# A change to a kernel

A Trainium2 kernel in raw Bass. Each change is traced through the code before it is run; then its result is given, and at the end why.

## The inputs

From the reference program:

~~~python
D_MODEL = 1024
BATCH = 1
SEQ = 256
DEPTH = 1
D_MIX = D_MODEL
C_CONV = D_MIX // 4
C_POOL = D_MIX // 4
C_ATTN = D_MIX - C_CONV - C_POOL
DIFF_HEADS = 4
DIFF_HEAD_DIM = C_ATTN // (2 * DIFF_HEADS)
CONV_WIDTH = 31
POOL_WINDOWS = (2, 4, 8, 16)
POOL_GROUP = C_POOL // len(POOL_WINDOWS)
N_IN = 2 * C_CONV + C_POOL + 3 * C_ATTN
N_EXPERT_GROUPS = 4
EXPERTS_PER_GROUP = 4
N_EXPERTS = N_EXPERT_GROUPS * EXPERTS_PER_GROUP
D_EXPERT = D_MODEL // 4
MOE_TOP_K = 2
ATTN_BLOCK = 128
NORM_EPS = 1e-6
CTX_LEN = 256
GRID_W = 64
CHUNK = 64
EPS = 1e-6
HG_DK = 128
HG_HEADS = D_MODEL // HG_DK
HG_DV = D_MODEL // HG_HEADS
HG_FDIM = HG_HEADS * HG_DK
HG_VDIM = HG_HEADS * HG_DV
ML_HEADS = 4
ML_DV = D_MODEL // ML_HEADS
ML_DK = ML_DV // 2
ML_QKDIM = ML_HEADS * ML_DK
ML_VDIM = ML_HEADS * ML_DV
CONV_W = 5
N_GROUPS = 4
EXPERTS_PER_GROUP_2 = 8
N_EXPERTS_2 = N_GROUPS * EXPERTS_PER_GROUP_2
TOP_K = 2
D_EXPERT_2 = 512
SEG_OFFSETS = tuple(int(o) for o in np.cumsum(SEG_SIZES))
def setup_inputs(seed=0):
    out = dict(first_inputs(seed))
    for name, value in second_inputs(seed + 1).items():
        if name != "x":
            out[name + "_2"] = value
    return out
def setup_inputs(seed=0):
    import zlib
    import numpy as np
    out = dict(_drawn_inputs(seed))
    spreads = {}
    factors = {'conv_b': 4.044,
     'conv_ln_g': 4.606,
     'conv_ln_b': 6.299,
     'conv_pw_b': 3.904,
     'pool_scale': 3.928,
     'q_norm_g': 4.39,
     'k_norm_g': 4.476,
     'router_g_b': 23.919,
     'router_e_b': 8.0,
     'ctx_2': 3.545,
     'b_ada_2': 3.578,
     'norm1_g_2': 8.0,
     'norm2_g_2': 5.136,
     'hg_lb_logits_2': 8.0,
     'hg_norm_g_2': 8.0,
     'ml_conv_b_2': 200.0,
     'ml_norm_g_2': 64.0,
     'b_group_2': 8.0,
     'b_router_2': 27.067,
     'final_norm_g_2': 22.105,
     'ml_conv_w_2': 3.903}
    for name, (base, spread) in spreads.items():
        noise = np.random.default_rng([zlib.crc32(name.encode()), seed]).standard_normal(out[name].shape)
        drawn = base * np.exp(spread * noise) if base else spread * noise
        out[name] = jnp.asarray(drawn.astype(out[name].dtype))
    for name, factor in factors.items():
        out[name] = (out[name] * factor).astype(out[name].dtype)
    return out
~~~

## The kernel

This version passes the check below. Parts that the changes do not touch are left out, as marked.

~~~python
import math
from contextlib import ExitStack
import numpy as np
import concourse.bass as bass
from concourse import mybir
from concourse.alu_op_type import AluOpType as ALU
F32 = mybir.dt.float32
I32 = mybir.dt.int32
U8 = mybir.dt.uint8
ACT = mybir.ActivationFunctionType
AX = mybir.AxisListType.X
P = 128
D = 1024
KD = D // P
T = 256
NT = T // P
EPS = 1e-6
C_CONV, CONV_W = 256, 31
WINDOWS = (2, 4, 8, 16)
PADP = max(WINDOWS)
HA, DH = 4, 64
LAM_INIT = 0.8 - 0.6 * math.exp(0.0)
GRID_W = 64
GRID_R = T // GRID_W
HG = 8
HB = 4
MLH, MLV = 4, 256
MLC = 5
LEVELS = [1 << n for n in range(7)]
FWD, BWD = 0, 1
LAT, CTX = 0, 1
NG = 4
E1, F1 = 4, 256
E2, F2 = 8, 512
BIG = 1e6
NEG = -1e30
RING = 4
SLOT = KD * 512
O_Q, O_FF, O_FB, O_HI, O_HG = 0, 1024, 2048, 3072, 4096
O_MQ, O_MK, O_MV, O_IF = 5120, 5632, 6144, 7168
O_MG, O_GA, O_GB = 7184, 8208, 9232
class Layout:
    def __init__(self):
        self.at, self.n = {}, 0
    def add(self, name, width):
        self.at[name] = (self.n, width)
        self.n += width
def cols_layout():
    lay = Layout()
    for name, width in [
        ("ident", P), ("ones", P), ("ones64", P), ("before", P), ("iota", P), ("iota8", 8),
        ("alibi", HA * T), ("inv_count", 2 * T), ("mask_f", P), ("mask_b", P),
        ("attn_norm_g", 8), ("ffn_norm_g", 8), ("norm1_g", 8), ("norm2_g", 8),
# ... lines 54 to 60 left out
def rows_layout():
    lay = Layout()
    for name, width in [("r1_b", NG + NG * E1), ("r2_b", NG + NG * E2), ("lambdas", 4 * DH), ("final_g", D)]:
        lay.add(name, width)
    return lay
COLS, ROWS = cols_layout(), rows_layout()
class Counter:
    def __init__(self, sem):
        self.sem, self.total, self.rel, self.loop = sem, 0, 0, None
    def bump(self, n):
        if self.loop is None:
            self.total += n
            return Mark(self, None, self.total)
        self.rel += n
        return Mark(self, self.loop, self.rel)
class Loop:
    def __init__(self, turns):
        self.turns, self.base, self.per = turns, {}, {}
class Mark:
    def __init__(self, counter, loop, k, back=0):
        self.counter, self.loop, self.k, self.back = counter, loop, k, back
    def last_turn(self):
        return Mark(self.counter, self.loop, self.k, 1)
    def value(self, loop, i):
        if self.loop is None:
            return self.k
        base, per = self.loop.base[self.counter], self.loop.per[self.counter]
        if self.loop is not loop:
            return base + (self.loop.turns - 1) * per + self.k
        least = base + self.k - self.back * per
        assert least > 0
        return i * per + least
class Later:
    def set(self, mark):
        self.mark, self.counter = mark, mark.counter
        return mark
    def value(self, loop, i):
        return self.mark.last_turn().value(loop, i)
class Later2:
    def set(self, mark):
        self.mark, self.counter = mark, mark.counter
        return mark
    def value(self, loop, i):
        return self.mark.value(loop, i)
class Queue:
    def __init__(self, prog, sem):
        self.prog, self.counter, self.items = prog, Counter(sem), []
        self.tail, self.ahead_part = [], False
    def do(self, fn, counter=None, n=1):
        c = counter or self.counter
        mark = c.bump(n)
        if self.ahead_part:
            self.prog.skipped[c] = self.prog.skipped.get(c, 0) + n
        self.put(lambda e, lp, i: (fn(e, i) if lp else fn(e)).then_inc(c.sem, n))
        return mark
    def put(self, item):
        self.items.append(item)
        if not self.ahead_part:
            self.tail.append(item)
    def step(self, fn):
        m = self.do(fn)
        self.wait(m)
        return m
    def wait(self, *marks):
        for m in marks:
            if m is None:
                continue
            if isinstance(m, (list, tuple)):
                self.wait(*m)
                continue
            self.put(lambda e, lp, i, m=m: e.wait_ge(m.counter.sem, m.value(lp, i)))
    def run(self, e):
        for item in self.items:
            if isinstance(item, tuple):
                loop, body, tail = item
                with e.Fori(0, loop.turns - (tail is not None)) as i:
                    for f in body:
                        f(e, loop, i)
                for f in tail or ():
                    f(e, loop, loop.turns - 1)
            else:
                item(e, None, None)
class Program:
    def __init__(self, nc, ctx):
        self.nc, self.ctx = nc, ctx
        self.pe, self.v, self.a, self.g, self.s = (
            Queue(self, self.sem(n)) for n in ("pe_done", "vector_done", "scalar_done", "gpsimd_done", "sync_done"))
        self.queues = [self.pe, self.v, self.a, self.g, self.s]
        self.counters = [q.counter for q in self.queues]
    def sem(self, name):
        return self.ctx.enter_context(self.nc.semaphore(name))
    def new_counter(self, name):
        c = Counter(self.sem(name))
        self.counters.append(c)
        return c
    def loop(self, turns, body):
        lp = Loop(turns)
        self.skipped = {}
        saved = [q.items for q in self.queues]
        for q in self.queues:
            q.items, q.tail = [], []
        for c in self.counters:
            lp.base[c], c.loop, c.rel = c.total, lp, 0
        body()
        for c in self.counters:
            lp.per[c] = c.rel
            c.total += turns * c.rel - self.skipped.get(c, 0)
            c.loop = None
        for q, before in zip(self.queues, saved):
            q.ahead_part = False
            if q.items:
                before.append((lp, q.items, q.tail if q is self.s else None))
            q.items, q.tail = before, []
def build(nc, d, y_out, dbg=None):
    ctx = ExitStack()
    with ctx:
        prog = Program(nc, ctx)
        pe, v, a, g, s = prog.pe, prog.v, prog.a, prog.g, prog.s
        def sb(name, width, dt=F32):
            return ctx.enter_context(nc.sbuf_tensor(name, [P, width], dt))[:, :]
        banks = [ctx.enter_context(nc.psum_tensor(f"bank{i}", [P, 512], F32))[:, :] for i in range(8)]
        cols = sb("cols", COLS.n)
        rows = sb("rows", ROWS.n)
        level_mask = sb("level_mask", 15 * P, U8)
        pick_row = sb("pick_row", 8 * P)
        x = sb("x", NT * D)
        small = sb("small", 512)
        w_route = [sb("w_route1", KD * (NG + NG * E1)), sb("w_route2", KD * (NG + NG * E2))]
        zone = sb("zone", 53000 - RING * SLOT - COLS.n - ROWS.n - 480 - 8 * P - NT * D - 512 - KD * (2 * NG + NG * (E1 + E2)) - 64)
        ring = [sb(f"ring{i}", SLOT) for i in range(RING)]
        slot_in = [prog.new_counter(f"slot_in{i}") for i in range(RING)]
        params_in = prog.new_counter("params_in")
        mask_in = prog.new_counter("mask_in")
        x_in = prog.new_counter("x_in")
        out_done = prog.new_counter("out_done")
        def C(name, i=0, n=1):
            o, _ = COLS.at[name]
            return cols[:, o + i:o + i + n]
        def Call(name):
            o, w = COLS.at[name]
            return cols[:, o:o + w]
        def R(name):
            o, w = ROWS.at[name]
            return rows[:, o:o + w]
        ident, ones = Call("ident"), Call("ones")
        class Zone:
            def __init__(self):
                self.n = 0
            def take(self, width):
                o = self.n
                self.n += width
                assert self.n <= zone.shape[1], (self.n, zone.shape)
                return zone[:, o:o + width]
        def join():
            marks = [Mark(q.counter, None, q.counter.total) for q in (pe, v, a, g) if q.counter.total]
            for q in (pe, v, a, g, s):
                q.wait([m for m in marks if m.counter is not q.counter])
        class Stream:
            def __init__(self):
                self.n = 0
                self.released = [None] * RING
            def load(self, *parts):
                k = self.n % RING
                self.n += 1
                s.wait(self.released[k])
                for dst, src in parts:
                    m = s.do(lambda e, dst=dst, src=src: e.dma_start(dst(ring[k]), src), slot_in[k], 16)
                return k, m
            def release(self, k, mark):
                self.released[k] = mark
        stream = Stream()
        def as_k(n, k=KD):
            return lambda slot: slot[:, 0:k * n].rearrange("p (k n) -> p k n", k=k)
        def column_chunk(w, c0, n=512):
            k, m = stream.load((as_k(n), w[:, c0:c0 + n].rearrange("(k p) n -> p k n", p=P)))
            return k, m, as_k(n)(ring[k])
        s.do(lambda e: e.dma_start(x.rearrange("p (t n) -> p t n", t=NT), d["x"][0].rearrange("(t p) n -> p t n", p=P)), x_in, 16)
        m_x = s.do(lambda e: e.dma_start(cols, d["cols"]), x_in, 16)
        z = Zone()
# ... lines 240 to 244 left out
        m_zero = [g.do(lambda e: e.memset(wpool, 0.0))]
        s.do(lambda e: e.dma_start(rows, d["rows"].broadcast_to([P, ROWS.n])), params_in, 16)
        mask_f32 = zone[:, zone.shape[1] - 15 * P:]
        m_mask = s.do(lambda e: e.dma_start(mask_f32, d["masks"]), mask_in, 16)
        s.do(lambda e: e.dma_start(pick_row[0:36, :], d["pick"]), params_in, 16)
        s.do(lambda e: e.dma_start(wp1, d["conv_pw_w"][0].rearrange("(k p) n -> p k n", p=P)), params_in, 16)
        for w_r, names, ne in ((w_route[0], ("router_g_w", "router_e_w"), E1), (w_route[1], ("w_group_2", "w_router_2"), E2)):
            wv = w_r.rearrange("p (k n) -> p k n", k=KD)
            for nm, lo, hi in ((names[0], 0, NG), (names[1], NG, NG + NG * ne)):
                s.do(lambda e, nm=nm, wv=wv, lo=lo, hi=hi: e.dma_start(wv[:, :, lo:hi], d[nm][0].rearrange("(k p) n -> p k n", p=P)), params_in, 16)
        s.wait(m_zero)
        for gi in range(4):
            o = 64 * (gi % 2)
            m_params = s.do(lambda e, gi=gi, o=o: e.dma_start(wpool[o:o + 64, gi // 2, o:o + 64], d["pool_w"][0, gi]), params_in, 16)
        chunk0 += [column_chunk(d["w_in"][0], 1024), column_chunk(d["w_in"][0], 1536, 256)]
        for q in (v, a, pe, g):
            q.wait(m_x)
        g.wait(m_mask)
        m_mask8 = g.do(lambda e: e.tensor_copy(level_mask, mask_f32))
        def rstd_of(src, dst, scale, after=()):
            v.wait(after)
            m = v.do(lambda e: e.tensor_scalar(dst, src, scale, EPS, ALU.mult, ALU.add))
            a.wait(m)
            m = a.do(lambda e: e.activation(dst, dst, ACT.Sqrt))
            v.wait(m)
            return v.step(lambda e: e.reciprocal(dst, dst))
        def norm_tokens(src, dst, stat, after=()):
            a.wait(after)
            for t in range(NT):
                m = a.do(lambda e, t=t: e.activation(dst[:, t * D:(t + 1) * D], src[:, t * D:(t + 1) * D], ACT.Square, accum_out=stat[:, t:t + 1]))
            rstd_of(stat[:, 0:NT], stat[:, 0:NT], 1.0 / D, m)
            out = []
            for t in range(NT):
                out.append(v.do(lambda e, t=t: e.tensor_scalar(dst[:, t * D:(t + 1) * D], src[:, t * D:(t + 1) * D], stat[:, t:t + 1], None, ALU.mult)))
            return out
        def to_channels(src, dst, scale, shift, after, free):
            pe.wait(after)
            out = []
            free = list(free)
# ... lines 284 to 302 left out
        def next_bank():
            turn[0] += 1
            return turn[0] % 2
        def project(chunk, j, rhs, n, b):
            pe.wait(bank_free[b])
            w = chunk[2]
            def fn(e):
                for k in range(KD):
                    m = e.matmul(banks[b][:, 0:n], w[:, k, j * P:(j + 1) * P], rhs(k), start=(k == 0), stop=(k == KD - 1))
                return m
            return pe.do(fn)
        def project_tokens(chunk, lhsT, n, b, bias=None, c0=0):
            pe.wait(bank_free[b])
            w = chunk[2]
            def fn(e):
                for k in range(KD):
                    m = e.matmul(banks[b][:, 0:n], lhsT(k), w[:, k, c0:c0 + n], start=(k == 0), stop=(k == KD - 1 and bias is None))
                if bias is not None:
                    m = e.matmul(banks[b][:, 0:n], ones[0:1, :], bias, start=False, stop=True)
                return m
            return pe.do(fn)
        def first_block():
# ... lines 325 to 331 left out
            U = T + CONV_W - 1
# ... lines 333 to 404 left out
                    def mm(e, i, k=k):
                        for kk in range(KD):
                            r = e.matmul(banks[k % 2][0:2, :], cc[:, kk, :], as_k(512)(ring[at_slot[k]])[:, kk, :], start=(kk == 0), stop=(kk == KD - 1))
                        return r
# ... lines 409 to 433 left out
            for n, win in enumerate(WINDOWS):
# ... lines 435 to 439 left out
                src = dst
            v.wait(Mark(v.counter, None, v.counter.total))
            m_dd = v.do(lambda e: e.tensor_tensor(dd, dd, pin[:, :, PADP:end], ALU.subtract))
            sq = z.take(8 * T).rearrange("p (j t) -> p j t", j=8)
# ... lines 444 to 489 left out
                def mm(e, h=h, blk=blk, nk=nk, b=b):
                    for mp in range(2):
                        o = 64 * mp
                        r = e.matmul(banks[b + mp][:, 0:nk], qk[o:o + 64, h, blk * P:(blk + 1) * P], qk[o:o + 64, 4 + h, 0:nk], start=True, stop=True)
                    return r
# ... lines 495 to 523 left out
                def mm(e, h=h, blk=blk, ob=ob, at=at):
                    o = (h % 2) * T + blk * P
                    for kt in range(blk + 1):
                        r = e.matmul(banks[ob][:, o:o + P], vv[:, kt, h * P:(h + 1) * P], at[:, kt * P:(kt + 1) * P], start=(kt == 0), stop=(kt == blk))
                    return r
# ... lines 529 to 556 left out
            def sum_channels(src, b):
                def mm(e):
                    for j in range(2):
                        r = e.matmul(banks[b][:, 0:T], ones, src[:, j, :], start=(j == 0), stop=(j == 1))
                    return r
                return pe.do(mm)
# ... lines 563 to 579 left out
            for j in range(2):
                b = 4 + j
                pe.wait(bank_free[b])
                def mm(e, j=j, b=b):
                    for k in range(2):
                        r = e.matmul(banks[b][:, 0:T], wp1[:, k, j * P:(j + 1) * P], yc[:, k, :], start=(k == 0), stop=(k == 1))
                    return r
                m = pe.do(mm)
                a.wait(m)
                bank_free[b] = a.do(lambda e, j=j, b=b: e.activation(mixT[:, j, :], banks[b][:, 0:T], ACT.Identity, bias=C("conv_pw_b", j)))
            m_conv = bank_free[b]
            mcol = small[:, 256:352].rearrange("p (n c) -> p n c", c=2)
            pe.wait(m_ada, bank_free[0])
            def mm(e):
                for n in range(48):
                    r = e.matmul(banks[0][:, 2 * n:2 * n + 2], ada[0:2, n * P:(n + 1) * P], ident[0:2, 0:2], start=True, stop=True)
                return r
# ... lines 597 to 599 left out
            v.step(lambda e: e.tensor_tensor(mcol, banks[0][:, 0:96].rearrange("p (n c) -> p n c", c=2), bada, ALU.add))
            bank_free[0] = Mark(v.counter, None, v.counter.total)
            scl1, scl2 = small[:, 352:368].rearrange("p (k c) -> p k c", c=2), small[:, 368:376]
            n1 = Call("norm1_g").rearrange("p (k o) -> p k o", o=1).to_broadcast([P, 8, 2])
            v.do(lambda e: e.scalar_tensor_tensor(scl1, mcol[:, 8:16, :], 1.0, n1, ALU.add, ALU.mult))
            m_mod = v.do(lambda e: e.scalar_tensor_tensor(scl2, mcol[:, 32:40, 0], 1.0, Call("norm2_g"), ALU.add, ALU.mult))
            pe.wait(m_att, m_pool, m_conv)
            m_x1 = []
            for nb in range(2):
                c = column_chunk(d["w_out"][0], nb * 512)
                pe.wait(c[1])
                for t in range(NT):
                    b = 2 * (nb % 2) + t
                    m = project_tokens(c, lambda k, t=t: mixT[:, k, t * P:(t + 1) * P], 512, b)
                    v.wait(m)
                    xs = x[:, t * D + nb * 512:t * D + (nb + 1) * 512]
                    bank_free[b] = v.do(lambda e, xs=xs, b=b: e.tensor_tensor(xs, xs, banks[b], ALU.add))
                    m_x1.append(bank_free[b])
                stream.release(c[0], m)
            join()
            assert z.n <= zone.shape[1] - 15 * P
            return mcol, scl1, scl2
        mcol, scl1, scl2 = first_block()
        if dbg is not None and dbg[0] == "x1":
            finish_debug(prog, nc, d, x, dbg, [m_x1], params_in)
            return emit(prog, nc, ctx)
        def moe(ne, nf, wr, bias, wg, wu, wd, scale, shift, acc, after):
            ft = nf // P
            nr = NG + NG * ne
            z = Zone()
            hx = z.take(NT * D)
            hg = z.take(NG * KD * P)
            gates_bc = z.take(NG * ne * P)
            selT = z.take(NG * T)
            hcur, gcur, scur = z.take(KD * P), z.take(ne * P), z.take(T)
            act = [z.take(ft * P) for _ in range(2)]
            sil = [z.take(ft * P) for _ in range(2)]
            ysb = z.take(D)
            slotid = z.take(NT * NG).rearrange("p (t g) -> p t g", t=NT)
            gates = z.take(NT * NG * ne).rearrange("p (t g e) -> p t g e", t=NT, g=NG)
            over = z.take(2)
            keep = z.n
            hr = z.take(KD * T).rearrange("p (k t) -> p k t", k=KD)
            lg = z.take(NT * nr).rearrange("p (t n) -> p t n", t=NT)
            oh = z.take(NT * NG).rearrange("p (t g) -> p t g", t=NT)
            tmp = z.take(NT * NG * ne)
            le = z.take(NT * ne).rearrange("p (t e) -> p t e", t=NT)
            l2 = z.take(NT * ne).rearrange("p (t e) -> p t e", t=NT)
            oh1 = z.take(NT * ne).rearrange("p (t e) -> p t e", t=NT)
            oh2 = z.take(NT * ne).rearrange("p (t e) -> p t e", t=NT)
            one = z.take(16 * NT).rearrange("p (n t) -> p n t", t=NT)
            z.n = keep
            sel = z.take(NT * NG * P).rearrange("p (t g s) -> p t g s", t=NT, g=NG)
            wsel = z.take(NT * ne * P).rearrange("p (t n) -> p t n", t=NT)
            stat = small[:, 0:8]
            m_n = norm_tokens(x, hx, stat, after)
            m_h = to_channels(hx, lambda k: hr[:, k, :], scale, shift, m_n, [None, None])
            pe.wait(m_h)
            wv = wr.rearrange("p (k n) -> p k n", k=KD)
            for t in range(NT):
                def mm(e, t=t):
                    for k in range(KD):
                        r = e.matmul(banks[0][:, t * nr:(t + 1) * nr], hr[:, k, t * P:(t + 1) * P], wv[:, k, :], start=(k == 0), stop=(k == KD - 1))
                    return r
                m = pe.do(mm)
            v.wait(m)
            bb = bias.unsqueeze(1).to_broadcast([P, NT, nr])
            v.step(lambda e: e.tensor_tensor(lg, banks[0][:, 0:NT * nr].rearrange("p (t n) -> p t n", t=NT), bb, ALU.add))
            def bc(col, n):
                return one[:, col, :].unsqueeze(2).to_broadcast([P, NT, n])
            def first_of_max(src, n, out, cm, ci):
                io = Call("iota")[:, 0:n].unsqueeze(1).to_broadcast([P, NT, n])
                v.step(lambda e: e.tensor_reduce(one[:, cm, :], src, AX, ALU.max))
                v.step(lambda e: e.tensor_tensor(out, src, bc(cm, n), ALU.is_lt))
                v.step(lambda e: e.scalar_tensor_tensor(out, out, BIG, io, ALU.mult, ALU.add))
                v.step(lambda e: e.tensor_reduce(one[:, ci, :], out, AX, ALU.min))
                v.step(lambda e: e.tensor_tensor(out, io, bc(ci, n), ALU.is_equal))
            lgg = lg[:, :, 0:NG]
            first_of_max(lgg, NG, oh, 0, 1)
            v.step(lambda e: e.tensor_tensor(tmp[:, 0:NT * NG].rearrange("p (t g) -> p t g", t=NT), lgg, bc(0, NG), ALU.subtract))
            m_d = Mark(v.counter, None, v.counter.total)
            a.wait(m_d)
            m = a.do(lambda e: e.activation(tmp[:, 0:NT * NG], tmp[:, 0:NT * NG], ACT.Exp))
# ... lines 683 to 708 left out
            def mm(e):
                e.matmul(banks[1][:, 0:NG], Call("before"), oh[:, 0, :], start=True, stop=True)
                e.matmul(banks[1][:, NG:2 * NG], Call("before"), oh[:, 1, :], start=True, stop=False)
                e.matmul(banks[1][:, NG:2 * NG], ones, oh[:, 0, :], start=False, stop=True)
                e.matmul(banks[1][:, 2 * NG:3 * NG], ones, oh[:, 0, :], start=True, stop=False)
                return e.matmul(banks[1][:, 2 * NG:3 * NG], ones, oh[:, 1, :], start=False, stop=True)
# ... lines 715 to 720 left out
            m_over = v.step(lambda e: e.tensor_copy(over[:, 0:1].bitcast(I32), over[:, 1:2]))
            def prepare(start):
                if start:
                    v.step(lambda e: e.tensor_scalar(slotid, slotid, -float(start), None, ALU.add))
                for t in range(NT):
                    for gi in range(NG):
                        m = v.do(lambda e, t=t, gi=gi: e.tensor_scalar(sel[:, t, gi, :], Call("iota"), slotid[:, t, gi:gi + 1], None, ALU.is_equal))
                v.wait(m)
                pe.wait(m)
                f = [None] * 4
                m_out = []
                for gi in range(NG):
                    for half in range(2):
                        b = half
                        def mm(e, gi=gi, half=half, b=b):
                            for kk in range(4):
                                k = half * 4 + kk
                                for t in range(NT):
                                    r = e.matmul(banks[b][:, kk * P:(kk + 1) * P], hx[:, t * D + k * P:t * D + (k + 1) * P], sel[:, t, gi, :], start=(t == 0), stop=(t == NT - 1))
                            return r
                        pe.wait(f[b])
                        m = pe.do(mm)
                        q = a if half else v
                        q.wait(m)
                        for kk in range(4):
                            k = half * 4 + kk
                            dst = hg[:, gi * D + k * P:gi * D + (k + 1) * P]
                            src = banks[b][:, kk * P:(kk + 1) * P]
                            sc_, sh_ = scale(k), None if shift is None else shift(k)
                            if q is v:
                                m = v.do(lambda e, dst=dst, src=src, sc_=sc_, sh_=sh_: e.tensor_scalar(dst, src, sc_, sh_, ALU.mult, *([] if sh_ is None else [ALU.add])))
                            else:
                                m = a.do(lambda e, dst=dst, src=src, sc_=sc_, sh_=sh_: e.activation(dst, src, ACT.Identity, bias=0.0 if sh_ is None else sh_, scale=sc_))
                        f[b] = m
                        m_out.append(m)
                    for t in range(NT):
                        if gi or t:
                            v.wait(m_w)
                        m = v.do(lambda e, t=t, gi=gi: e.tensor_tensor(wsel[:, t, :].rearrange("p (e s) -> p e s", e=ne), sel[:, t, gi, :].unsqueeze(1).to_broadcast([P, ne, P]), gates[:, t, gi, :].unsqueeze(2).to_broadcast([P, ne, P]), ALU.mult))
                        m_w = m if t == 0 and gi == 0 else m_w
                    pe.wait(m)
                    for nb in range(ne * P // 512):
                        b = 2 + nb
                        def mm(e, nb=nb, b=b):
                            for t in range(NT):
                                r = e.matmul(banks[b], ones, wsel[:, t, nb * 512:(nb + 1) * 512], start=(t == 0), stop=(t == NT - 1))
                            return r
                        pe.wait(f[b])
                        m_w = pe.do(mm)
                        a.wait(m_w)
                        o = gi * ne * P + nb * 512
                        f[b] = a.do(lambda e, o=o, b=b: e.activation(gates_bc[:, o:o + 512], banks[b], ACT.Copy))
                    m_out.append(f[b])
                for gp in range(NG // 2):
                    b = 4 + gp
                    for gi in range(2):
                        for t in range(NT):
                            m = pe.do(lambda e, gi=gi, t=t, gp=gp, b=b: e.transpose(banks[b][:, gi * T + t * P:gi * T + (t + 1) * P], sel[:, t, 2 * gp + gi, :], ident))
                    a.wait(m)
                    m_out.append(a.do(lambda e, gp=gp, b=b: e.activation(selT[:, gp * 2 * T:(gp + 1) * 2 * T], banks[b], ACT.Copy)))
                return m_out
            pack = 2 if nf == F1 else 1
            def sources(ex):
                return (wg[bass.ds(ex, 1)].rearrange("o (k p) f -> p (o k) f", p=P), wu[bass.ds(ex, 1)].rearrange("o (k p) f -> p (o k) f", p=P),
                        wd[bass.ds(ex, 1)].rearrange("o (k p) n -> p (o k) n", p=P))
            half_a = lambda slot: slot[:, 0:KD * nf].rearrange("p (k n) -> p k n", k=KD)
            half_b = lambda slot: slot[:, KD * nf:2 * KD * nf].rearrange("p (k n) -> p k n", k=KD)
            down_a = lambda slot: slot[:, 0:ft * D].rearrange("p (k n) -> p k n", k=ft)
            down_b = lambda slot: slot[:, ft * D:2 * ft * D].rearrange("p (k n) -> p k n", k=ft)
# ... lines 790 to 802 left out
                        plan.append(("g", ex, [(half_a, 0, ex)]))
                        plan.append(("u", ex, [(half_a, 1, ex)]))
                    if ex > 0:
                        plan.append(("d", ex - 1, [(down_a, 2, ex - 1)]))
            assert len(plan) % RING == 0
            base = stream.n
            def load_chunk(j, turn_of):
                k = (base + j) % RING
                for view, which, ex in plan[j][2]:
                    def go(e, i=None, view=view, which=which, ex=ex, k=k):
                        t0 = turn_of(i)
                        return e.dma_start(view(ring[k]), sources(t0 * nx + ex)[which])
                    m = s.do(go, slot_in[k], 16)
                return m
            def groups(m_ready):
                for k in range(RING):
                    s.wait(stream.released[(base + k) % RING])
                    load_chunk(k, lambda i: 0)
                for q in (pe, v, a, g):
                    q.wait(m_ready)
                def turn():
                    ahead = [Later() for _ in range(RING)]
                    loaded = ahead + [None] * (len(plan) - RING)
                    released = [None] * len(plan)
                    rel = [Later2() for _ in plan]
                    for j in range(RING, len(plan)):
                        s.wait(rel[j - RING])
                        loaded[j] = load_chunk(j, lambda i: i)
                    s.ahead_part = True
                    for j in range(RING):
                        s.wait(rel[len(plan) - RING + j])
# ... lines 834 to 871 left out
                            def mm(e, i, bk=bk, w=w):
                                for f_ in range(ft):
                                    for k in range(KD):
                                        r = e.matmul(bk[:, f_ * P:(f_ + 1) * P], w[:, k, f_ * P:(f_ + 1) * P], hcur[:, k * P:(k + 1) * P], start=(k == 0), stop=(k == KD - 1))
                                return r
# ... lines 877 to 904 left out
                        def mm(e, i):
                            for f_ in range(ft):
                                for nb in range(2):
                                    r = e.matmul(banks[4 + nb], act[p2][:, f_ * P:(f_ + 1) * P], w[:, f_, nb * 512:(nb + 1) * 512],
                                                 start=(el == 0 and f_ == 0), stop=(el == ne - 1 and f_ == ft - 1))
                            return r
# ... lines 911 to 917 left out
                    def scatter(gl):
# ... lines 919 to 926 left out
                        for n, (t, nb) in enumerate([(t, nb) for t in range(NT) for nb in range(2)]):
# ... lines 928 to 931 left out
                            v.wait(m)
                            av = acc[:, t * D + nb * 512:t * D + (nb + 1) * 512]
                            v.wait(state.get(("acc", t, nb)) or prev_acc[t * 2 + nb])
                            m = v.do(lambda e, i, av=av, b=b: e.tensor_tensor(av, av, banks[b], ALU.add))
                            state["add", n] = m
                            state["acc", t, nb] = m
                            if gl == groups_per_turn - 1:
                                prev_acc[t * 2 + nb].set(m)
# ... lines 940 to 944 left out
                    for what, ex, _ in plan:
                        if what in ("u", "gu"):
                            gate_up(ex)
                        if what == "d":
                            down(ex)
                            if pack == 2:
                                down(ex + 1)
                    for k in range(RING):
                        stream.released[(base + k) % RING] = rel[len(plan) - RING + k].mark
                prog.loop(turns, turn)
            m_ready = prepare(0)
            groups(m_ready)
        moe(E1, F1, w_route[0], R("r1_b"), d["w_gate"][0], d["w_up"][0], d["w_down"][0],
            lambda k: C("ffn_norm_g", k), None, x, [])
        join()
        if dbg is not None and dbg[0] == "x2":
            finish_debug(prog, nc, d, x, dbg, [m_x1], params_in)
            return emit(prog, nc, ctx)
        w2 = d["w_in_2"][0]
        for i_ in range(8):
            bank_free[i_] = None
        z = Zone()
        hT = z.take(KD * 2 * T).rearrange("p (k t) -> p k t", k=KD)
        yaT = z.take(KD * T).rearrange("p (k t) -> p k t", k=KD)
        brow = z.take(2048)
        w_if = z.take(KD * P).rearrange("p (k n) -> p k n", k=KD)
        keep_gla = z.n
        cx, xn, cn = z.take(NT * D), z.take(NT * D), z.take(NT * D)
        w16 = z.take(KD * 16).rearrange("p (k n) -> p k n", k=KD)
        s.do(lambda e: e.dma_start(cx.rearrange("p (t n) -> p t n", t=NT), d["ctx_2"][0].rearrange("(t p) n -> p t n", p=P)), params_in, 16)
        s.do(lambda e: e.dma_start(brow[0:1, 0:1024], d["b_in_2"][0:1, O_HI:O_HI + 1024]), params_in, 16)
        s.do(lambda e: e.dma_start(brow[0:1, 1024:2048], d["b_in_2"][0:1, O_MV:O_MV + 1024]), params_in, 16)
        m_small = s.do(lambda e: e.dma_start(w16, w2[:, O_IF:O_IF + 16].rearrange("(k p) n -> p k n", p=P)), params_in, 16)
        m = g.do(lambda e: e.memset(w_if, 0.0))
        g.wait(m, m_small)
# ... lines 980 to 997 left out
        def gated_linear_attention():
# ... lines 999 to 1004 left out
            AT = z.take(HB * 4 * T).rearrange("p (h s t) -> p h s t", h=HB, s=4)
            SL = HB * T
# ... lines 1007 to 1062 left out
                    def mm(e, t=t, b=b):
                        for h in range(HB):
                            for dr in range(2):
                                r = e.matmul(banks[b][:, h * P:(h + 1) * P], kk_[:, dr, h * T + t * P:h * T + (t + 1) * P], q_[:, h * T + t * P:h * T + (t + 1) * P], start=(dr == 0), stop=(dr == 1))
                        return r
# ... lines 1068 to 1086 left out
                                def mm(e, t=t, b=b, dr=dr):
                                    for h in range(HB):
                                        o = h * T + t * P
                                        r = e.matmul(banks[b][:, h * P:(h + 1) * P], kk_[:, dr, o:o + P], qd[:, dr, o:o + P], start=True, stop=True)
                                    return r
# ... lines 1092 to 1101 left out
                            def mm(e, kt=kt, qt=qt, b=b, dr=dr):
                                for h in range(HB):
                                    r = e.matmul(banks[b][:, h * P:(h + 1) * P], kk_[:, dr, h * T + kt * P:h * T + (kt + 1) * P], qd[:, dr, h * T + qt * P:h * T + (qt + 1) * P], start=True, stop=True)
                                return r
# ... lines 1106 to 1127 left out
                    def mm(e, h=h, cti=cti, b=b):
                        for dr in range(2):
                            o = SL + h * T + cti * P
                            r = e.matmul(banks[b][:, cti * T:(cti + 1) * T], kk_[:, dr, o:o + P], qd[:, dr, h * T:(h + 1) * T], start=(dr == 0), stop=(dr == 1))
                        return r
# ... lines 1133 to 1141 left out
                    def mm(e, hp=hp, b=b):
                        for o in range(2):
                            h = 2 * hp + o
                            for st in range(4):
                                r = e.matmul(banks[b][:, o * T:(o + 1) * T], v_[:, st, h * P:(h + 1) * P], AT[:, h, st, :], start=(st == 0), stop=(st == 3))
                        return r
# ... lines 1148 to 1182 left out
        def mlstm():
# ... lines 1184 to 1194 left out
            PADM = MLC // 2
            W = T + 2 * PADM
# ... lines 1197 to 1201 left out
            def permuted(ap):
                return ap.rearrange("p (r c) -> p c r", r=GRID_R)
# ... lines 1204 to 1214 left out
            def mm(e):
                for k in range(KD):
                    r = e.matmul(banks[2], w_if[:, k, :], hT[:, k, :], start=(k == 0), stop=(k == KD - 1))
                return r
# ... lines 1219 to 1224 left out
            def turned(dst, src, o, o2):
                v.do(lambda e: e.tensor_copy(dst[0:4, :], src[o:o + 4, :]))
                v.do(lambda e: e.tensor_copy(dst[32:36, 0:T], src[o2:o2 + 4, T - 1::-1]))
                return v.do(lambda e: e.tensor_copy(dst[32:36, T:2 * T], src[o2:o2 + 4, 2 * T - 1:T - 1:-1]))
            turned(rw["LI"], rw["fr"], 0, 32)
            v.wait(turned(rw["LF"], rw["fr"], 64, 96))
            H = slice(0, 36)
            LI, LF, B_, M_ = (rw[n][H, :] for n in ("LI", "LF", "B", "M"))
# ... lines 1233 to 1240 left out
            for j in range(4):
                v.do(lambda e, j=j: e.tensor_tensor_scan(B_[:, j * P:(j + 1) * P], ones[0:36, :], LF[:, j * P:(j + 1) * P], 0.0, ALU.mult, ALU.add))
            v.wait(Mark(v.counter, None, v.counter.total))
            CS = [rw["CS0"][H, :], rw["CS1"][H, :]]
            for qs in (0, 1):
# ... lines 1246 to 1252 left out
            CO = [rw["CO0"], rw["CO1"]]
# ... lines 1254 to 1262 left out
            def mm(e):
                for qo in range(2):
                    for st in range(4):
                        o = (qo * 4 + st) * 36
                        r = e.transpose(banks[2][:, o:o + 36], CO[qo][0:36, st * P:(st + 1) * P], ident[0:36, 0:36])
                for t in range(2):
                    o = (8 + t) * 36
                    r = e.transpose(banks[2][:, o:o + 36], NMr[0:36, t * P:(t + 1) * P], ident[0:36, 0:36])
                return r
# ... lines 1272 to 1279 left out
                def mm(e, n=n, b=b):
                    for o in range(2):
                        r = e.matmul(banks[b][:, o * T:(o + 1) * T], pick_row[0:36, (2 * n + o) * P:(2 * n + o + 1) * P], Rr[0:36, :], start=True, stop=True)
                    return r
# ... lines 1284 to 1354 left out
                    def mm(e, h=h, qo=qo, sb_=sb_):
                        for st in range(4):
                            r = e.matmul(banks[sb_][:, st * P:(st + 1) * P], kT[:, h, st // 2, (st % 2) * P:(st % 2 + 1) * P], qT[:, h, qo * P:(qo + 1) * P], start=True, stop=True)
                        return r
# ... lines 1359 to 1374 left out
                        def mm(e, eb=eb, lat=lat, h=h, ob=ob):
                            for st in [0, 1, *lat]:
                                r = e.matmul(banks[ob][:, 0:MLV + 1], eb[:, st * P:(st + 1) * P], va[:, st, h, :], start=(st == 0), stop=(st == lat[-1]))
                            return r
# ... lines 1379 to 1441 left out
        for part, (og, wname, src_) in enumerate(((O_GA, "w_branch_a_2", yaT), (O_GB, "w_branch_b_2", ybT))):
            for nb in range(2):
# ... lines 1444 to 1446 left out
                for j in range(4):
# ... lines 1448 to 1459 left out
                    else:
# ... lines 1461 to 1465 left out
                        t_s[k % 2] = m_y[k]
                stream.release(c1[0], m1)
                stream.release(c2[0], m2)
        def row_of(col0, dst, pair_):
            pe.wait([bank_free[b] for b in pair_])
            def mm(e):
                for k in range(KD):
                    r = e.matmul(banks[pair_[k // 4]][:, (k % 4) * P:(k % 4 + 1) * P], mcol[:, col0 + k, 0:1].to_broadcast([P, P]), ident, start=True, stop=True)
                return r
            m = pe.do(mm)
            a.wait(m)
            for n, b in enumerate(pair_):
                bank_free[b] = a.do(lambda e, n=n, b=b: e.activation(dst[:, n * 512:(n + 1) * 512], banks[b], ACT.Copy))
            return bank_free[pair_[1]]
# ... lines 1480 to 1482 left out
        pe.wait([m_y[k] for k in range(KD)])
# ... lines 1484 to 1486 left out
        for nb in range(2):
            c = column_chunk(d["w_out_2"][0], nb * 512)
            pe.wait(c[1])
            for t in range(NT):
# ... lines 1491 to 1494 left out
                xs = x[:, t * D + nb * 512:t * D + (nb + 1) * 512]
                m_t[n_ % 2] = v.do(lambda e, n_=n_, xs=xs: e.tensor_tensor(xs, xs, mt[n_ % 2], ALU.add))
                bank_free[b] = m_t[n_ % 2]
                n_ += 1
            stream.release(c[0], m)
        join()
        if dbg is not None and dbg[0] == "x3":
            finish_debug(prog, nc, d, x, dbg, [], params_in)
            return emit(prog, nc, ctx)
        acc = zone[:, zone.shape[1] - NT * D:]
        m = g.do(lambda e: e.memset(acc, 0.0))
        v.wait(m)
        moe(E2, F2, w_route[1], R("r2_b"), d["w_gate_2"][0], d["w_up_2"][0], d["w_down_2"][0],
            lambda k: scl2[:, k:k + 1], lambda k: mcol[:, 24 + k, 0:1], acc, [])
        join()
        for i_ in range(8):
            bank_free[i_] = None
        z = Zone()
        g2 = z.take(D)
        on = z.take(NT * D)
        m = row_of(40, g2, (0, 1))
        v.wait(m)
        for t in range(NT):
            ts_ = slice(t * D, (t + 1) * D)
            v.step(lambda e, ts_=ts_: e.tensor_tensor(acc[:, ts_], acc[:, ts_], g2, ALU.mult))
            m = v.step(lambda e, ts_=ts_: e.tensor_tensor(x[:, ts_], x[:, ts_], acc[:, ts_], ALU.add))
        m_n = norm_tokens(x, on, small[:, 0:8], m)
        for t in range(NT):
# ... lines 1523 to 1528 left out
def m_pe_last(pe):
    return Mark(pe.counter, None, pe.counter.total)
def finish_debug(prog, nc, d, src, dbg, marks, cnt):
    s = prog.s
    s.wait([Mark(q.counter, None, q.counter.total) for q in prog.queues if q.counter.total])
    m = s.do(lambda e: e.dma_start(dbg[1], src), cnt, 16)
    s.wait(m)
def emit(prog, nc, ctx):
    block = ctx.enter_context(nc.Block())
    block.sync(lambda e: prog.s.run(e))
    block.tensor(lambda e: prog.pe.run(e))
    block.vector(lambda e: prog.v.run(e))
    block.scalar(lambda e: prog.a.run(e))
    block.gpsimd(lambda e: prog.g.run(e))
def pack_cols(i):
    def tiles(vec):
        return np.reshape(vec, (-1, P)).T
# ... lines 1546 to 1556 left out
    parts = {
        "ident": np.eye(P), "ones": np.ones((P, P)), "ones64": np.kron(np.eye(2), np.ones((64, 64))),
        "before": np.triu(np.ones((P, P)), 1), "iota": np.tile(p, (P, 1)), "iota8": np.tile(np.arange(8), (P, 1)),
# ... lines 1560 to 1567 left out
        "q_norm_g": np.tile(i["q_norm_g"][0], 2)[:, None], "k_norm_g": np.tile(i["k_norm_g"][0], 2)[:, None],
# ... lines 1569 to 1576 left out
    for name, (_, w) in COLS.at.items():
        assert parts[name].shape == (P, w), (name, parts[name].shape)
    return np.concatenate([np.asarray(parts[name], f) for name in COLS.at], axis=1)
def pack_rows(i):
    parts = [i["router_g_b"][0], i["router_e_b"][0], i["b_group_2"][0], i["b_router_2"][0],
             i["lambda_q1"][0], i["lambda_k1"][0], i["lambda_q2"][0], i["lambda_k2"][0], i["final_norm_g_2"]]
    return np.concatenate(parts)[None, :]
def level_masks():
    p = np.arange(P)
    out = [np.eye(P)]
    for m in LEVELS:
        same = (p[:, None] // (2 * m)) == (p[None, :] // (2 * m))
        out.append(same & ((p[:, None] // m) % 2 == 0) & ((p[None, :] // m) % 2 == 1))
    out += [m.T for m in out[1:]]
    return np.concatenate([m.astype(np.float32) for m in out], axis=1)
def row_picks():
    out = np.zeros((36, 8, P), np.float32)
    for n in range(8):
        out[32 * (n // 4) + n % 4, n] = 1.0
    return out.reshape(36, 8 * P)
WEIGHTS = ["x", "w_in", "conv_pw_w", "pool_w", "w_out", "router_g_w", "router_e_w", "w_gate", "w_up", "w_down",
           "ctx_2", "w_ada_2", "w_in_2", "b_in_2", "w_branch_a_2", "w_branch_b_2", "w_out_2", "w_group_2", "w_router_2",
           "w_gate_2", "w_up_2", "w_down_2"]
def program(arrays, dbg=None):
    import concourse.bacc as bacc
    nc = bacc.Bacc("TRN2", target_bir_lowering=False, num_devices=1)
    d = {n: nc.dram_tensor(n + "_dram", a.shape, mybir.dt.from_np(a.dtype), kind="ExternalInput").ap() for n, a in arrays.items()}
    out = nc.dram_tensor("out_dram", (1, T, D), F32, kind="ExternalOutput").ap()
    if dbg:
        dbg = (dbg[0], nc.dram_tensor("dbg", dbg[1], F32, kind="ExternalOutput").ap())
    with nc.allow_non_contiguous_dma(reason="short rows of small parameters"):
        build(nc, d, out, dbg)
    return nc
def arrays_of(inputs):
    i = {n: np.asarray(a) for n, a in inputs.items()}
    arrays = {n: np.ascontiguousarray(i[n]) for n in WEIGHTS}
    arrays |= {"cols": pack_cols(i), "rows": pack_rows(i), "masks": level_masks(), "pick": row_picks()}
    return arrays
def kernel(**inputs):
    from concourse.bass_utils import run_bass_kernel_spmd
    arrays = arrays_of(inputs)
    nc = program(arrays)
    r = run_bass_kernel_spmd(nc, [{n + "_dram": a for n, a in arrays.items()}], core_ids=[0])
    return r.results[0]["out_dram"]
DBG = {'hgrn': (128, 2048), 'mlstm': (128, 2048), 'mlq':(128,1024)}
~~~

## The check

Each version is built for the chip and then run in the instruction-level simulator with its race detector on. The run must end, and the outputs must be finite and agree with the reference within bounds. A version can fail by a data race, a semaphore race, a deadlock, NaN or inf, wrong values, a read of memory that it has not written, or a refusal by the build. The simulator fills memory that was never written with NaN and refuses most reads of bytes that still belong to an earlier tile.

## Change 1, to the kernel above

~~~diff
--- before.py
+++ after.py
@@ -34,6 +34,7 @@
 E2, F2 = 8, 512
 BIG = 1e6
 NEG = -1e30
+LEAD = 256
 RING = 4
 SLOT = KD * 512
 O_Q, O_FF, O_FB, O_HI, O_HG = 0, 1024, 2048, 3072, 4096
@@ -129,8 +130,8 @@
                 self.wait(*m)
                 continue
             self.put(lambda e, lp, i, m=m: e.wait_ge(m.counter.sem, m.value(lp, i)))
-    def run(self, e):
-        for item in self.items:
+    def run(self, e, items=None):
+        for item in self.items if items is None else items:
             if isinstance(item, tuple):
                 loop, body, tail = item
                 with e.Fori(0, loop.turns - (tail is not None)) as i:
@@ -138,8 +139,15 @@
                         f(e, loop, i)
                 for f in tail or ():
                     f(e, loop, loop.turns - 1)
+            elif isinstance(item, Branch):
+                n = e.value_load(item.number, min_val=0, max_val=item.most)
+                with e.If(n > item.above):
+                    self.run(e, item.items[self])
             else:
                 item(e, None, None)
+class Branch:
+    def __init__(self, number, most, above):
+        self.number, self.most, self.above, self.items = number, most, above, {}
 class Program:
     def __init__(self, nc, ctx):
         self.nc, self.ctx = nc, ctx
@@ -171,6 +179,21 @@
             if q.items:
                 before.append((lp, q.items, q.tail if q is self.s else None))
             q.items, q.tail = before, []
+    def branch(self, number, most, above, name, body):
+        br = Branch(number, most, above)
+        saved = [(q.items, q.counter) for q in self.queues]
+        before = [Mark(q.counter, None, q.counter.total) for q in self.queues if q.counter.total]
+        for q in self.queues:
+            q.items, q.counter = [], self.new_counter(f"{name}_{q.counter.sem.name}")
+            q.wait([m for m in before if m.counter is not dict(zip(self.queues, saved))[q][1]])
+            q.put(lambda e, lp, i, c=q.counter: e.sem_inc(c.sem, LEAD))
+            q.counter.total = LEAD
+        body()
+        after = [Mark(q.counter, None, q.counter.total) for q in self.queues]
+        for q, (items, counter) in zip(self.queues, saved):
+            q.wait([m for m in after if m.counter is not q.counter])
+            br.items[q] = q.items
+            q.items, q.counter = items + [br], counter
 def build(nc, d, y_out, dbg=None):
     ctx = ExitStack()
     with ctx:
@@ -219,12 +242,13 @@
             def __init__(self):
                 self.n = 0
                 self.released = [None] * RING
+                self.slot_in = slot_in
             def load(self, *parts):
                 k = self.n % RING
                 self.n += 1
                 s.wait(self.released[k])
                 for dst, src in parts:
-                    m = s.do(lambda e, dst=dst, src=src: e.dma_start(dst(ring[k]), src), slot_in[k], 16)
+                    m = s.do(lambda e, dst=dst, src=src: e.dma_start(dst(ring[k]), src), self.slot_in[k], 16)
                 return k, m
             def release(self, k, mark):
                 self.released[k] = mark
@@ -621,9 +645,9 @@
             return mcol, scl1, scl2
         mcol, scl1, scl2 = first_block()
         if dbg is not None and dbg[0] == "x1":
-            finish_debug(prog, nc, d, x, dbg, [m_x1], params_in)
+            finish_debug(prog, nc, d, x, dbg, [], params_in)
             return emit(prog, nc, ctx)
-        def moe(ne, nf, wr, bias, wg, wu, wd, scale, shift, acc, after):
+        def moe(name, ne, nf, wr, bias, wg, wu, wd, scale, shift, acc, after):
             ft = nf // P
             nr = NG + NG * ne
             z = Zone()
@@ -812,13 +836,13 @@
                     def go(e, i=None, view=view, which=which, ex=ex, k=k):
                         t0 = turn_of(i)
                         return e.dma_start(view(ring[k]), sources(t0 * nx + ex)[which])
-                    m = s.do(go, slot_in[k], 16)
+                    m = s.do(go, stream.slot_in[k], 16)
                 return m
             def groups(m_ready):
                 for k in range(RING):
                     s.wait(stream.released[(base + k) % RING])
                     load_chunk(k, lambda i: 0)
-                for q in (pe, v, a, g):
+                for q in (pe, v, a):
                     q.wait(m_ready)
                 def turn():
                     ahead = [Later() for _ in range(RING)]
@@ -954,11 +978,20 @@
                 prog.loop(turns, turn)
             m_ready = prepare(0)
             groups(m_ready)
-        moe(E1, F1, w_route[0], R("r1_b"), d["w_gate"][0], d["w_up"][0], d["w_down"][0],
+            def second_pass():
+                released, stream.released = stream.released, [None] * RING
+                stream.slot_in = [prog.new_counter(f"{name}_slot_in{k}") for k in range(RING)]
+                groups(prepare(P))
+                stream.released, stream.slot_in = released, slot_in
+            for q in prog.queues:
+                q.wait(m_over)
+            s.wait(stream.released)
+            prog.branch(over[0:1, 0:1].bitcast(I32), T, P, name, second_pass)
+        moe("moe1", E1, F1, w_route[0], R("r1_b"), d["w_gate"][0], d["w_up"][0], d["w_down"][0],
             lambda k: C("ffn_norm_g", k), None, x, [])
         join()
         if dbg is not None and dbg[0] == "x2":
-            finish_debug(prog, nc, d, x, dbg, [m_x1], params_in)
+            finish_debug(prog, nc, d, x, dbg, [], params_in)
             return emit(prog, nc, ctx)
         w2 = d["w_in_2"][0]
         for i_ in range(8):
@@ -1504,7 +1537,7 @@
         acc = zone[:, zone.shape[1] - NT * D:]
         m = g.do(lambda e: e.memset(acc, 0.0))
         v.wait(m)
-        moe(E2, F2, w_route[1], R("r2_b"), d["w_gate_2"][0], d["w_up_2"][0], d["w_down_2"][0],
+        moe("moe2", E2, F2, w_route[1], R("r2_b"), d["w_gate_2"][0], d["w_up_2"][0], d["w_down_2"][0],
             lambda k: scl2[:, k:k + 1], lambda k: mcol[:, 24 + k, 0:1], acc, [])
         join()
         for i_ in range(8):
~~~

### Trace

1. Hunks in order.
 - `LEAD = 256` is a new constant.
 - `Queue.run` gains an `items` argument and a `Branch` case: `value_load`, then `If(n > above)`, then recursion.
 - `Program.branch` swaps each queue's counter for a fresh semaphore, raises it by 256, traces the body and closes with cross waits.
 - `Stream.slot_in` replaces the direct name in two places.
 - The debug calls drop `m_x1`.
 - `moe` takes `name`.
 - `groups` drops g from the `m_ready` wait.
 - `second_pass` runs `groups(prepare(P))` behind `over[0:1, 0:1]`, once per `moe`.

2. Recursion. Do the items reach the right engine? `br.items[q] = q.items` stores under the queue, and `self.run(e, item.items[self])` reads the same key. Inside the body, `prog.loop` saves the branch's list and appends its tuple there. `items + [br]` then places the branch behind all earlier items. The outer call passes no list and takes `self.items`. This closes.

3. Counters at entry. Take v. `before` holds the old totals. `q.items, q.counter = [], self.new_counter(...)` evaluates the right side first, so the name comes from the old semaphore. `wait` receives the other engines' marks, then `sem_inc(c.sem, LEAD)`, and `total = LEAD`. The first `v.step` in `prepare(P)` waits for 257, met only by 256 plus its own increment. Does a foreign increment enter? `do` uses `counter or self.counter`, so only that engine raises it. Each `moe` calls `branch` once with its own name, so no semaphore is reused.

4. Why 256? `Later` gives `base + k - per` at trip 0, guarded by `assert least > 0`. With base at least 256 plus what `prepare` adds, a v value such as base + 5 - per stays positive if per is below about 260. `turn` is partly left out, so per cannot be formed. The printed pieces (gate/up and down products, four adds per group) suggest a smaller number. At trip 0 such a wait is already met; does that lose the order against the first pass's additions to `acc`? v's own old additions are covered by pe, which waits on v's old total at entry, and v then waits on pe before adding. Closed through the `before` marks.

5. Ring. The fresh `slot_in` totals start at 0, without LEAD. For slot 0, `load_chunk(k, lambda i: 0)` raises it by 16 or more before the loop. The ahead load at the end of a turn has k equal to per, so trip 0 gives base + per - per = base, at least 16. A middle trip adds per each time. On the last trip `tail` omits the ahead loads, and `skipped` subtracts them. The arithmetic holds. `released` is `[None] * RING` inside, but `s.wait(stream.released)` outside and pe's total inside cover the old readers. Restoring the old list afterwards is valid when the body is skipped.

6. Second `prepare` when the body runs: it rewrites `slotid`, `sel`, `hg`, `gates_bc`, `selT` and banks 0 to 5, with `f = [None] * 4`. Could old readers still be active? Every queue enters after the totals of the others. `slotid` is shifted by -128, so rank 128 becomes 0 and the earlier ranks turn negative. `hx` and `gates` lie below `keep` and are not overwritten by `sel` or `wsel`. This is right for groups of 129 to 256 tokens.

7. Exit when taken: `after` waits on each other engine's final branch value, s and g included at 256. A queue omits its own mark, but later cross-engine chains carry it. Exit when skipped: does an outside wait name a branch counter? `join` uses the restored counters, `released` is restored, and `bank_free` is set to None after each `moe`. No hang arises there.

8. Loss of the g wait. `prepare` puts no work on g, and no printed line of `groups` does either. Lines of `turn` are left out. g still waits for `m_over` before its load.

9. The new reads. Who writes `over[:, 0:1]`? `m_over = v.step(... tensor_copy(over[:, 0:1].bitcast(I32), over[:, 1:2]))`, and all five queues wait for it. Column 0 is an integer there, and a count is at most 256 = `most`. The bytes are therefore written first.

10. Are those bytes overwritten before a slow engine reads them? In moe1 `over` starts at 2048+4096+2048+1024+1024+512+256+512+512+1024+8+32 = 13096. Afterwards `xn` covers 11264 to 13311, so column 13096 is rewritten. If the body is skipped, `join` names only the old totals, reached before pe's `value_load`. Is pe's or g's read ordered before the writer of `xn`? s is ordered through its later DMA of `cx` if the writer depends on it; g through the memset of `w_if` only if the writer depends on that. The writer of `xn` and its waits are in left-out lines. So for pe no printed line closes this. In time the read comes early: pe reaches it right after its last product, while v still has additions to do before `join` lets others through, and g reads shortly after `m_over`. The value read would be right. Only a detector that tracks register loads would object.

11. In moe2, `over` begins past 11264, since `gates_bc` alone is 4096 wide. The later `g2` and `on` end at 3072, so the same question does not arise there.

12. Is the body run? The earlier version ran one pass of 128 slots per group and agreed with the reference, which suggests counts at most 128, hence a skip. Both paths have consistent counts.

13. Capacity: 2 × (5 + 4) = 18 more semaphores. The Trainium skill gives 256 per NeuronCore, and the printed ones before are about 13. No SBUF is added.

14. Weighing. Counter, ring and buffer orders close on both paths. The riskiest new access is pe's `value_load` of `over` against the later write of `xn`. The line that puts its value first is the `q.wait(m_over)` for every queue, but the protection after it rests on unprinted lines and on timing. The forecast is a pass, with a data race as the main alternative.

Verdict before the run: it passes the check (chance of passing: 62 in 100).

### Result

The version failed with a data race.

~~~text
RaceCondition: Single-core race (core 0)
WRITE(zone) without proper synchronization with prior op READ(zone) which is Pool_sequencer instruction #17, but this WRITE is only synchronized with Pool_sequencer instructions through #14.
Prior Instruction I-9918 :  PL TensorLoad wait:S[vector_done]>=215 out=[R[Pool_tmp_load_zone_9917]] in=[dt.int32@zone_set+13096:[[27916, 1], [1, 1]]] 
Current Instruction I-9117 : ACT Activation out=[dt.float32@zone_set+12288:[[27916, 128], [1, 1024]], dt.float32@small_set+1:[[512, 128], [1, 1]]] in=[dt.float32@x_set+1024:[[2048, 128], [1, 1024]], 0, 1, 0] func=ActivationFunctionType.Square  update:S[scalar_done]++1
~~~

## Trying a fix

Step 10 found it: Pool's TensorLoad #17 reads `over` at zone column 13096, and the `Square` ACTIVATE writes columns 12288 to 13311 ordered only after #14. One repair is that every queue, including s, signals its read on the skipped path too.

~~~diff
--- before.py
+++ after.py
@@ -142,4 +142,5 @@
             elif isinstance(item, Branch):
                 n = e.value_load(item.number, min_val=0, max_val=item.most)
+                e.sem_inc(item.read[self].sem, LEAD)
                 with e.If(n > item.above):
                     self.run(e, item.items[self])
@@ -148,5 +149,5 @@
 class Branch:
     def __init__(self, number, most, above):
-        self.number, self.most, self.above, self.items = number, most, above, {}
+        self.number, self.most, self.above, self.items, self.read = number, most, above, {}, {}
 class Program:
     def __init__(self, nc, ctx):
@@ -187,5 +188,5 @@
             q.items, q.counter = [], self.new_counter(f"{name}_{q.counter.sem.name}")
             q.wait([m for m in before if m.counter is not dict(zip(self.queues, saved))[q][1]])
-            q.put(lambda e, lp, i, c=q.counter: e.sem_inc(c.sem, LEAD))
+            br.read[q] = q.counter
             q.counter.total = LEAD
         body()
@@ -195,4 +196,5 @@
             br.items[q] = q.items
             q.items, q.counter = items + [br], counter
+            q.wait([Mark(c, None, LEAD) for o, c in br.read.items() if o is not q])
 def build(nc, d, y_out, dbg=None):
     ctx = ExitStack()
~~~

Each sequencer raises its branch semaphore by 256 after its load on either path, and every queue waits for the other four behind the branch. ACT therefore writes `xn` only after all reads. No semaphore or space is added, and counts inside the body are unchanged. The old counters gain no increment that could overtake engine work. The main risk is how the detector treats `sem_inc`, which now runs even when the body is skipped; a hidden second race is less likely. Chance of passing: 83 in 100.

The patched version passed the check.

The failing message and this pass together bear out that the order from Pool's load to the write of `xn` was missing. No printed result shows the taken body at work, and the patched version was not run on a chip. The patch cures the fault; its waits after moe2 add order for which the printed lines show no need. "every queue, including s" is too wide: ACT's own load precedes its write in its queue. The waits could also stand in `join()`, which was not run. Later work now waits for sync's load too.

## Why change 1 failed

A register load from SBUF counts as a read, and a write that reuses its bytes must be ordered after it; the rule comes from the message. The earlier passing kernel computes `over` too, but prints no `value_load`, so no printed line there makes such a read.

On a chip, the Trainium skill's overview calls unsynchronised access to the same memory a real hazard. Pool's load is due long before the write, so a wrong value there is improbable, and no run on a chip shows one (not run).

The trace in hindsight. Step 10 reached the right place, but then argued from time, "The value read would be right. Only a detector that tracks register loads would object", although the check runs with a race detector. Step 14 made that part of the ground for a pass. Its "Counter, ring and buffer orders close on both paths" is false for the skipped path: the order between the loads of `over` and the reuse of its bytes did not close.

The printed lines made the race likely, though not certain: `value_load` has no `then_inc`, `branch` puts the old counter back, and `norm_tokens` waits only for `after`, whose value in the call that writes `xn` is in left-out lines. The memset of `w_if` and the DMA of `cx` come after the loads on Pool and sync, but a norm of `x` needs neither buffer. Step 10 named both as orders only if the writer depends on them, which was right, but then carried only pe forward as open.

For the skipped exit, step 7 asked only whether a wait could hang. The same restored counters also leave every engine's load outside `join`, which it did not ask. The message reports one pair only; the loads of `over` on pe and sync may be in the same position in the failing version. The patched version signals all five loads, so it covers them as well.

To carry over. When a change makes engines load a register from SBUF that is later reused, check that, for each load on another engine than the writer's, some semaphore raised after the load orders the reusing write, on the skipped path of the branch as well. An early read in time is no order for the race detector.
